# Deeper read-ahead of the expert value blocks, with reordered spare homes and later loads of the attention key and value weights

A Trainium2 kernel in raw Bass, reviewed for correctness before it was run.

## The reference

~~~python
import math
import jax, jax.numpy as jnp
from jax import lax
import numpy as np
D_MODEL = 1024
BATCH = 1
SEQ = 256
DEPTH = 2
CHUNK = 64
N_MIXERS = 2
N_CONV_LAYERS = (DEPTH + 1) // 2
N_MLA_LAYERS = DEPTH // 2
CONV_WIDTH = 31
MLA_HEADS = 8
MLA_NOPE = 128
MLA_ROPE = 64
MLA_V = 128
MLA_Q_RANK = 384
MLA_KV_RANK = 256
ROPE_THETA = 10000.0
Q_BLOCK = 128
PEER_HEADS = 8
PEER_N_KEYS = 128
PEER_N_EXPERTS = PEER_N_KEYS * PEER_N_KEYS
PEER_D_QUERY = 256
PEER_TOPK = 16
PEER_TOKEN_BLOCK = 128
LN_EPS = 1e-5
RMS_EPS = 1e-6
DEEPNORM_ALPHA = (2 * DEPTH) ** 0.25
DEEPNORM_BETA = (8 * DEPTH) ** -0.25
kernel_name = 'hybrid_conv_mla_peer_deepnorm'
def layer_norm(x, g, b):
    xf = x.astype(jnp.float32)
    mu = jnp.mean(xf, axis=-1, keepdims=True)
    var = jnp.mean(jnp.square(xf - mu), axis=-1, keepdims=True)
    y = (xf - mu) * lax.rsqrt(var + LN_EPS)
    return (y * g.astype(jnp.float32) + b.astype(jnp.float32)).astype(x.dtype)
def rms_norm(x, g):
    xf = x.astype(jnp.float32)
    y = xf * lax.rsqrt(jnp.mean(jnp.square(xf), axis=-1, keepdims=True) + RMS_EPS)
    return (y * g.astype(jnp.float32)).astype(x.dtype)
def rope_tables(positions):
    inv = 1.0 / (ROPE_THETA ** (jnp.arange(0, MLA_ROPE, 2, dtype=jnp.float32) / MLA_ROPE))
    ang = positions.astype(jnp.float32)[..., None] * inv
    return jnp.cos(ang), jnp.sin(ang)
def rotary(t, cos, sin):
    half = t.shape[-1] // 2
    t1, t2 = t[..., :half], t[..., half:]
    cos = cos.astype(t.dtype)
    sin = sin.astype(t.dtype)
    return jnp.concatenate([t1 * cos - t2 * sin, t2 * cos + t1 * sin], axis=-1)
def conv_module(x, w_in, b_in, w_dw, b_dw, ln_g, ln_b, w_out, b_out):
    h = x @ w_in + b_in
    a, gate = jnp.split(h, 2, axis=-1)
    h = a * jax.nn.sigmoid(gate)
    h = lax.conv_general_dilated(
        h, w_dw[:, None, :], window_strides=(1,), padding=[(CONV_WIDTH - 1, 0)],
        dimension_numbers=('NWC', 'WIO', 'NWC'), feature_group_count=D_MODEL) + b_dw
    h = jax.nn.silu(layer_norm(h, ln_g, ln_b))
    return h @ w_out + b_out
def mla_mixer(x, cos, sin, w_in, q_norm, kv_norm, w_uq, w_uk, w_uv, w_out):
    B, S, _ = x.shape
    c = x @ w_in
    c_q = rms_norm(c[..., :MLA_Q_RANK], q_norm)
    c_kv = rms_norm(c[..., MLA_Q_RANK:MLA_Q_RANK + MLA_KV_RANK], kv_norm)
    k_rope = rotary(c[..., MLA_Q_RANK + MLA_KV_RANK:], cos, sin)
    q = (c_q @ w_uq).reshape(B, S, MLA_HEADS, MLA_NOPE + MLA_ROPE)
    q_nope = q[..., :MLA_NOPE]
    q_rope = rotary(q[..., MLA_NOPE:], cos[:, :, None, :], sin[:, :, None, :])
    k_nope = (c_kv @ w_uk).reshape(B, S, MLA_HEADS, MLA_NOPE)
    v = (c_kv @ w_uv).reshape(B, S, MLA_HEADS, MLA_V)
    scale = (MLA_NOPE + MLA_ROPE) ** -0.5
    nb = S // Q_BLOCK
    key_chunk = jnp.arange(S) // CHUNK
    def to_blocks(t):
        return t.reshape(B, nb, Q_BLOCK, *t.shape[2:]).swapaxes(0, 1)
    def attend(args):
        qn, qr, start = args
        s = (jnp.einsum('bqhd,bkhd->bhqk', qn, k_nope)
             + jnp.einsum('bqhr,bkr->bhqk', qr, k_rope)).astype(jnp.float32) * scale
        q_chunk = (start + jnp.arange(Q_BLOCK)) // CHUNK
        mask = key_chunk[None, :] <= q_chunk[:, None]
        s = jnp.where(mask, s, jnp.finfo(jnp.float32).min)
        p = jax.nn.softmax(s, axis=-1).astype(v.dtype)
        return jnp.einsum('bhqk,bkhd->bqhd', p, v)
    starts = jnp.arange(nb, dtype=jnp.int32) * Q_BLOCK
    o = lax.map(attend, (to_blocks(q_nope), to_blocks(q_rope), starts))
    o = o.swapaxes(0, 1).reshape(B, S, MLA_HEADS * MLA_V)
    return o @ w_out
def peer(x, w_q, sub_keys, u, v):
    B, S, D = x.shape
    T = B * S
    xt = x.reshape(T, D)
    q = (xt @ w_q).reshape(T, PEER_HEADS, 2, PEER_D_QUERY // 2)
    s = jnp.einsum('thpd,pnd->thpn', q, sub_keys).astype(jnp.float32)
    sv, si = lax.top_k(s, PEER_TOPK)
    cand = sv[:, :, 0, :, None] + sv[:, :, 1, None, :]
    cv, ci = lax.top_k(cand.reshape(T, PEER_HEADS, PEER_TOPK * PEER_TOPK), PEER_TOPK)
    i1 = jnp.take_along_axis(si[:, :, 0, :], ci // PEER_TOPK, axis=-1)
    i2 = jnp.take_along_axis(si[:, :, 1, :], ci % PEER_TOPK, axis=-1)
    experts = (i1 * PEER_N_KEYS + i2).reshape(T, PEER_HEADS * PEER_TOPK)
    gates = jax.nn.softmax(cv, axis=-1).reshape(T, PEER_HEADS * PEER_TOPK).astype(x.dtype)
    nb = T // PEER_TOKEN_BLOCK
    def expert_block(args):
        xb, eb, gb = args
        ub = jnp.take(u, eb, axis=0)
        a = jax.nn.gelu(jnp.einsum('td,tkd->tk', xb, ub), approximate=False) * gb
        vb = jnp.take(v, eb, axis=0)
        return jnp.einsum('tk,tkd->td', a, vb)
    y = lax.map(expert_block, (xt.reshape(nb, PEER_TOKEN_BLOCK, D),
                               experts.reshape(nb, PEER_TOKEN_BLOCK, -1),
                               gates.reshape(nb, PEER_TOKEN_BLOCK, -1)))
    return y.reshape(B, S, D)
def setup_inputs(seed: int = 0) -> dict:
    key = jax.random.key(seed)
    ks = jax.random.split(key, 32)
    f32 = jnp.float32
    D, L, Lc, Lm = D_MODEL, DEPTH, N_CONV_LAYERS, N_MLA_LAYERS
    nrm = lambda k, shape, s: jax.random.normal(k, shape, f32) * s
    gain = lambda k, shape: 1.0 + 0.02 * jax.random.normal(k, shape, f32)
    x = jax.random.normal(ks[0], (BATCH, SEQ, D), f32)
    offsets = jax.random.randint(ks[1], (BATCH, 1), 0, 4096, dtype=jnp.int32)
    positions = offsets + jnp.arange(SEQ, dtype=jnp.int32)[None, :]
    return {
        'x': x,
        'positions': positions,
        'conv_w_in': nrm(ks[2], (Lc, D, 2 * D), D ** -0.5),
        'conv_b_in': nrm(ks[3], (Lc, 2 * D), 0.02),
        'conv_w_dw': nrm(ks[4], (Lc, CONV_WIDTH, D), CONV_WIDTH ** -0.5),
        'conv_b_dw': nrm(ks[5], (Lc, D), 0.02),
        'conv_ln_g': gain(ks[6], (Lc, D)),
        'conv_ln_b': nrm(ks[7], (Lc, D), 0.02),
        'conv_w_out': nrm(ks[8], (Lc, D, D), D ** -0.5 * DEEPNORM_BETA),
        'conv_b_out': nrm(ks[9], (Lc, D), 0.02),
        'mla_w_in': nrm(ks[10], (Lm, D, MLA_Q_RANK + MLA_KV_RANK + MLA_ROPE), D ** -0.5),
        'mla_q_norm': gain(ks[11], (Lm, MLA_Q_RANK)),
        'mla_kv_norm': gain(ks[12], (Lm, MLA_KV_RANK)),
        'mla_w_uq': nrm(ks[13], (Lm, MLA_Q_RANK, MLA_HEADS * (MLA_NOPE + MLA_ROPE)), MLA_Q_RANK ** -0.5),
        'mla_w_uk': nrm(ks[14], (Lm, MLA_KV_RANK, MLA_HEADS * MLA_NOPE), MLA_KV_RANK ** -0.5),
        'mla_w_uv': nrm(ks[15], (Lm, MLA_KV_RANK, MLA_HEADS * MLA_V), MLA_KV_RANK ** -0.5 * DEEPNORM_BETA),
        'mla_w_out': nrm(ks[16], (Lm, MLA_HEADS * MLA_V, D), (MLA_HEADS * MLA_V) ** -0.5 * DEEPNORM_BETA),
        'peer_w_q': nrm(ks[17], (L, D, PEER_HEADS * PEER_D_QUERY), D ** -0.5),
        'peer_sub_keys': nrm(ks[18], (L, 2, PEER_N_KEYS, PEER_D_QUERY // 2), (PEER_D_QUERY // 2) ** -0.5),
        'peer_u': nrm(ks[19], (L, PEER_N_EXPERTS, D), D ** -0.5),
        'peer_v': nrm(ks[20], (L, PEER_N_EXPERTS, D), DEEPNORM_BETA),
        'ln1_g': gain(ks[21], (L, D)),
        'ln1_b': nrm(ks[22], (L, D), 0.02),
        'ln2_g': gain(ks[23], (L, D)),
        'ln2_b': nrm(ks[24], (L, D), 0.02),
    }
def reference(x, positions, conv_w_in, conv_b_in, conv_w_dw, conv_b_dw, conv_ln_g, conv_ln_b,
              conv_w_out, conv_b_out, mla_w_in, mla_q_norm, mla_kv_norm, mla_w_uq, mla_w_uk,
              mla_w_uv, mla_w_out, peer_w_q, peer_sub_keys, peer_u, peer_v,
              ln1_g, ln1_b, ln2_g, ln2_b):
    cos, sin = rope_tables(positions)
    for i in range(DEPTH):
        j = i // N_MIXERS
        if i % N_MIXERS == 0:
            mix = conv_module(x, conv_w_in[j], conv_b_in[j], conv_w_dw[j], conv_b_dw[j],
                              conv_ln_g[j], conv_ln_b[j], conv_w_out[j], conv_b_out[j])
        else:
            mix = mla_mixer(x, cos, sin, mla_w_in[j], mla_q_norm[j], mla_kv_norm[j],
                            mla_w_uq[j], mla_w_uk[j], mla_w_uv[j], mla_w_out[j])
        x = layer_norm(DEEPNORM_ALPHA * x + mix, ln1_g[i], ln1_b[i])
        ff = peer(x, peer_w_q[i], peer_sub_keys[i], peer_u[i], peer_v[i])
        x = layer_norm(DEEPNORM_ALPHA * x + ff, ln2_g[i], ln2_b[i])
    return x
_drawn_inputs = setup_inputs
def setup_inputs(seed=0):
    import zlib
    import numpy as np
    out = dict(_drawn_inputs(seed))
    spreads = {}
    factors = {'mla_q_norm': 8.0, 'mla_kv_norm': 8.0}
    for name, (base, spread) in spreads.items():
        noise = np.random.default_rng([zlib.crc32(name.encode()), seed]).standard_normal(out[name].shape)
        drawn = base * np.exp(spread * noise) if base else spread * noise
        out[name] = __import__('jax').numpy.asarray(drawn.astype(out[name].dtype))
    for name, factor in factors.items():
        out[name] = (out[name] * factor).astype(out[name].dtype)
    return out
~~~

## The kernel before

This version passed the check below.

Parts that the change does not touch are left out, as marked.

~~~python
from contextlib import ExitStack
import concourse.bass as bass
from concourse import mybir
F32 = mybir.dt.float32
F32R = mybir.dt.float32r
F16 = mybir.dt.float16
I32 = mybir.dt.int32
U32 = mybir.dt.uint32
ACT = mybir.ActivationFunctionType
ALU = mybir.AluOpType
AX = mybir.AxisListType
P = 128
D = 1024
T = 256
HALVES = T // P
KD = D // P
DEPTH = 2
ALPHA = float((2 * DEPTH) ** 0.25)
LN_EPS = 1e-5
RMS_EPS = 1e-6
TAPS = 31
PAD = TAPS - 1
ROW = PAD + T + 2
PE_CHUNKS = (5, 6)
POOL_CHUNK = 7
DIAG_LOADS = 4
DIAG_AT = (3, 5, 7, 9, 11, 13)
ROWS_AT, COPY_AT = 20, 20
LANES = ((0, 1), (2, 3))
SHARED, SHARED_TAPS = 4, 22
AHEAD = 12
GLU_AT = {28: 2, 42: 3, 56: 4, 70: 5, 84: 6, 98: 7}
PRODUCTS = 6
GROUPS = 4
PER_GROUP = KD // GROUPS
HEADS = 8
NOPE, ROPE = 128, 64
Q_RANK, KV_RANK = 384, 256
KQ, KKV = Q_RANK // P, KV_RANK // P
CHUNK = 64
SCALE = float((NOPE + ROPE) ** -0.5)
MASKED = -1e30
PH = 8
NKEYS = 128
TOPK = 16
HP = 2 * PH
LOWEST = -3.0e38
RING = 3
BANKS = 4
EARLY = 40
EXP_AT = 27
PICK_LOWS = (25, 31)
TALL, WIDE = 4, 4
CANDS = TALL * TOPK + (TOPK - TALL) * WIDE
BATCH = 8
BATCHES = T // BATCH
PER_BATCH = 2
GATE_SCALE = 2.0 ** 15
assert EARLY + PER_BATCH * BATCHES <= NKEYS
OUT_HIGHS = (0, 1, 2, 3, 4, 5, 7, 8)
OUT_LAG, OUT_WHOLE, OUT_TURN = 2, 2, 3
ANGLES_AT = (16, 24, 32, 40)
TRIG_AT = 56
WEIGHTS_AT = (94, 98, 102, 106, 110, 114)
STREAM = [("conv_in", 2 * KD), ("conv_out", KD), ("wq0", HP), ("u0", NKEYS), ("v0", NKEYS),
          ("mla_in", KQ + KKV + 1), ("mla_out", KD), ("wq1", HP), ("u1", NKEYS), ("v1", NKEYS)]
FIRST, BLOCKS = {}, {}
_g = 0
for _name, _n in STREAM:
    FIRST[_name], BLOCKS[_name] = _g, _n
    _g += _n
LEAD = {"wq0": 4, "mla_in": KQ + KKV + 1, "wq1": 4}
LEAD_COLS = 512
PROJECTED = {"wq0": KD}
PROJECTED["u0"] = PROJECTED["wq0"] + HP - LEAD["wq0"]
PROJECTED["wq1"] = PROJECTED["u0"] + NKEYS
PROJECTED["u1"] = PROJECTED["wq1"] + HP - LEAD["wq1"]
PARTS = 2
PART = KD // PARTS
X_PARTS = 4
X_PART = KD // X_PARTS
SPLITS_BEFORE = [X_PARTS + HALVES * GROUPS + HALVES * PARTS * _n for _n in range(2 * DEPTH - 1)]
C_BIN, C_BDW, C_LNG, C_LNB, C_TAPS = 0, 2 * KD, 3 * KD, 4 * KD, 5 * KD
CONV_COLS = 5 * KD + KD * TAPS
M_FREQ = KQ + KKV
MLA_COLS = KQ + KKV + 1
LN_ROWS = [3, 2, 2, 2]
TAIL = 8
TURN_AFTER = 2
GROW_FROM, GROW_EVERY = 72, 9
FAR = {}
def far(name, n, slot):
    FAR[FIRST[name] + n] = slot
for _n, _room in enumerate((91, 99, 107, 44, 52)):
    far("conv_out", RING + _n, _room)
for _n, _room in enumerate((64, 75, 83, 0)):
    far("wq0", _n, _room)
V_FAR = (32, 40, 48, 56, 64, 0, 8, 16, 24)
for _layer in range(DEPTH):
    for _i in range(GROW_FROM, NKEYS + (LEAD["mla_in"] if _layer == 0 else 0)):
        _k = (_i - GROW_FROM) % (len(V_FAR) + RING)
        if _k < len(V_FAR):
            far(f"v{_layer}", _i, V_FAR[_k])
for _n, _room in enumerate((74, 82, 90, 12, 100)):
    far("mla_out", RING + _n, _room)
for _n, _room in enumerate((112, 120, 0, 20)):
    far("wq1", _n, _room)
OUT_LOWS_POOL = [FIRST["conv_out"] + _n for _n in (1, 2, 3, 4, 5, 7)]
USED_BEFORE = {}
_last = {}
for _c in range(_g):
    _home = ("far", FAR[_c]) if _c in FAR else _c % RING
    if _home in _last and (_c not in FAR or _last[_home] >= _c - 2 * (len(V_FAR) + RING)):
        USED_BEFORE[_c] = _last[_home] + 1
    _last[_home] = _c
def last_high(c):
    n = c - FIRST["v0"] if c < FIRST["mla_in"] else c - FIRST["v1"]
    return c + RING + max(0, n - GROW_FROM + 1) // GROW_EVERY
def bank_of(n):
    return (n + RING) % BANKS
def gated_tokens(n):
    return min(T, BATCH * ((n - EARLY) // PER_BATCH + 1))
def program(nc, x_rows, x_cols, positions, conv_par, diag, mla_par, ln_par, keys, w_uq, w_uk, w_uv,
            blocks, out):
    with ExitStack() as ctx:
        def sb(name, shape, dtype=F32):
            return ctx.enter_context(nc.sbuf_tensor(name, shape, dtype))
        def sem(name):
            return ctx.enter_context(nc.semaphore(name))
        big_at = -(-nc.sbuf_base // 32) * 32
        big = sb("big", [P, NKEYS, T])
        far_homes = nc.alloc_sbuf_tensor_at("far_homes", [P, NKEYS, T], F32R, offset=big_at)
        raw = sb("raw", [P, RING, D])
        high = sb("high", [P, RING, D], F32R)
        low = sb("low", [P, RING, D], F32R)
        xT_high = sb("xT_high", [P, KD, T], F32R)
        xT_low = sb("xT_low", [P, KD, T], F32R)
        x = sb("x", [P, HALVES, D])
        aux = sb("aux", [P, 3 * D])
        iota = sb("iota", [P, P])
        ident = sb("ident", [P, P])
        ones = sb("ones", [P, P])
        index2 = sb("index2", [P, BATCHES, 2, BATCH, 2], F16)
        gate2 = sb("gate2", [P, BATCHES, 2, BATCH, 2], F16)
        iota16 = sb("iota16", [P, P], F16)
        warm = sb("warm", [P, 4])
        stats = sb("stats", [P, 64])
        mla_p = sb("mla_p", [P, MLA_COLS])
        work = ctx.enter_context(nc.psum_tensor("work", [P, 4, 512], F32))
        y = ctx.enter_context(nc.psum_tensor("y", [P, 4, 512], F32))
        def room(slot, width, dtype=None):
            flat = big[:].rearrange("p b t -> p (b t)")[:, slot * T:slot * T + width]
            return flat if dtype is None else flat.bitcast(dtype)
        xT_in = room(0, KD * T).rearrange("p (k t) -> p k t", k=KD)
        conv_p = room(8, CONV_COLS)
# ... lines 156 to 159 left out
        row_stats = room(10, 64)
        diagonals = room(60, len(PE_CHUNKS) * TAPS * P).rearrange("p (c m) -> p c m", m=TAPS * P)
        products = room(0, PRODUCTS * T).rearrange("p (s t) -> p s t", t=T)
        pool_sums = room(40, 2 * T).rearrange("p (s t) -> p s t", s=2)
# ... lines 164 to 205 left out
        att_st = room(72, 64)
        uq_w = room(74, 12 * KQ * P).rearrange("p (j k c) -> p j k c", k=KQ, c=P)
        uk_w = room(92, HEADS * KKV * P).rearrange("p (j k c) -> p j k c", k=KKV, c=P)
        uv_w = room(100, KKV * D).rearrange("p (k n) -> p k n", n=D)
        k_masked = room(108, 2 * T).rearrange("p (q t) -> p q t", q=2)
        landed = [sem(f"block_landed_{s}") for s in range(RING)]
# ... lines 212 to 218 left out
        first_low = sem("first_half_block_low")
        diag_in = [sem(f"diagonals_in_{c}") for c in range(len(PE_CHUNKS))]
        conv_par_in = sem("conv_parameters_in")
        keys_in = sem("keys_in")
        x_in = sem("x_in")
        ln_in = [sem(f"ln_rows_in_{n}") for n in range(2 * DEPTH)]
        w_uq_in = sem("query_weights_in")
        w_ukv_in = sem("key_and_value_weights_in")
        mla_par_in = sem("mla_parameters_in")
        consts = sem("constants_made")
        pool_fill = sem("pool_fill")
        a_high = sem("a_high_made")
        a_low = sem("a_low_made")
        x_ready = [sem("x_half_0_normalised"),
                   sem("x_half_1_normalised")]
# ... lines 234 to 411 left out
        def _(pe):
            def wait_low(c):
                pe.wait_ge(low_made[c % RING], c // RING + 1)
            def project_block(name, c, splits=None, release=False):
# ... lines 416 to 418 left out
                if name[0] == "u":
                    out_ = work[:, bank_of(c - first), 0:T]
                    if c >= first + BANKS:
                        pe.wait_ge(emptied, c - BANKS + 1 - first + PROJECTED[name])
                elif name == "conv_in":
                    out_ = work[:, c % BANKS, 0:T]
                    if c >= BANKS:
                        chunk, gate = divmod(c - BANKS, 2)
                        pe.wait_ge(emptied if gate else glu_ok, chunk + 1)
                else:
                    out_ = work[:, c % RING, 0:T]
                    full = first + LEAD.get(name, 0)
# ... lines 431 to 433 left out
                for k in range(KD):
                    if splits is not None and k % X_PART == 0:
                        wait_xT(splits + k // X_PART)
                        if k == 0:
                            pe.wait_ge(first_low, 1)
                        elif k == PART:
                            wait_low(c)
                    cols = slice(k * P, (k + 1) * P)
                    for n, (w, m) in enumerate(((w_high, xT_high), (w_high, xT_low), (w_low, xT_high))):
                        mm = nc.tensor.matmul(out_, w[:, cols], m[:, k, :],
                                              start=(k == 0 and n == 0),
                                              stop=(k == KD - 1 and n == 2))
                    if release and k == RING - 1:
                        mm.then_inc(xT_free, 1)
                mm.then_inc(block_used, 1)
            def project(name, lo=0, hi=None, splits=None):
                first = FIRST[name]
                for c in range(first + lo, first + (hi or BLOCKS[name])):
                    project_block(name, c, splits if c == first else None)
            def lead(name, norm, h, blocks, width, out_):
                rows = slice(h * P, (h + 1) * P)
                for m in blocks:
                    c = FIRST[name] + m
# ... lines 457 to 459 left out
                    for n_in in range(D // width):
                        k = (m - blocks[0]) * (D // width) + n_in
                        if k % PART == 0:
                            wait_xT(SPLITS_BEFORE[norm] + PARTS * h + k // PART + 1)
                        cols = slice(n_in * width, (n_in + 1) * width)
                        for n, (a, w) in enumerate(((xT_high, w_high), (xT_high, w_low), (xT_low, w_high))):
                            mm = nc.tensor.matmul(out_, a[:, k, rows], w[:, cols],
                                                  start=(k == 0 and n == 0),
                                                  stop=(k == KD - 1 and n == 2))
                    if h == HALVES - 1:
                        mm.then_inc(block_used, 1)
                return mm
            def turn_rows(dst, src, n):
                for j in range(n):
                    cols = slice(j * P, (j + 1) * P)
                    mm = nc.tensor.transpose(dst[:, cols], src[:, cols], ident[:])
                return mm
            def combine_block(a_slot, c, start, stop, halves=range(HALVES), sides=range(2)):
                w_high, w_low = high_at(c), low_at(c)
                for h in halves:
                    rows = slice(h * P, (h + 1) * P)
                    for n, (a, v) in enumerate(((xT_high, w_high), (xT_high, w_low), (xT_low, w_high))):
                        for m in sides:
                            mm = nc.tensor.matmul(y[:, 2 * h + m, :], a[:, a_slot, rows],
                                                  v[:, m * 512:(m + 1) * 512],
                                                  start=(start and n == 0), stop=(stop and n == 2))
                if HALVES - 1 in halves and 1 in sides:
                    mm.then_inc(block_used, 1)
                return mm
            def combine_second_half(part, norm, blocks, turn_after, wait_block=None):
                for n in blocks:
                    if wait_block is not None:
                        wait_block(n)
                    mm = part(n, (1,), (0,))
                mm.then_inc(y_left, 1)
                for i, n in enumerate(blocks):
                    if i == turn_after and norm < 2 * DEPTH - 1:
                        turn_half(norm, 0)
                    part(n, (1,), (1,))
            def combine_tail(first, norm, wait_block, whole, wait_half=None):
                def part(n, halves, sides=range(2)):
                    return combine_block(n, first + n, whole and n == 0, n == TAIL - 1, halves, sides)
                for n in range(TAIL):
                    wait_block(first + n)
# ... lines 504 to 506 left out
            def turn_half(n, h):
                for k in range(KD):
                    if h == 0 and k == 0:
                        pe.wait_ge(x_ready[0], n + 1)
                    elif h == 1 and k % PART == 0:
                        pe.wait_ge(x_ready[1], PARTS * n + k // PART + 1)
                    mm = nc.tensor.transpose(work[:, 2 * h + k // 4, (k % 4) * P:(k % 4 + 1) * P],
# ... lines 514 to 532 left out
            for c, k in enumerate(PE_CHUNKS):
                pe.wait_ge(glu_ok, k + 1)
                pe.wait_ge(diag_in[c], 16 * DIAG_LOADS)
                for w in range(TAPS):
                    mm = nc.tensor.matmul(y[:, c, 0:T], diagonals[:, c, w * P:(w + 1) * P],
                                          padded[:, k, w:w + T], start=(w == 0), stop=(w == TAPS - 1))
                    if c == 1 and w == ROWS_AT:
                        pe.wait_ge(emptied, KD)
                        pe.wait_ge(glu_ok, KD)
# ... lines 542 to 552 left out
            pe.wait_ge(pe_conv_ok, 2)
            to_rows(PE_CHUNKS[1]).then_inc(rows_mm, 1)
            def wait_conv(c):
                n = c - FIRST["conv_out"]
                wait_low(c)
                if n % PER_GROUP == 0:
                    wait_xT(X_PARTS + n // PER_GROUP + 1)
                if n in (2, 4):
                    to_columns(1, n // 2 - 1)
            def wait_conv_half(n):
                if n % PER_GROUP == 0:
                    wait_xT(X_PARTS + GROUPS + n // PER_GROUP + 1)
            to_columns(0, 0)
            to_columns(0, 1)
            combine_tail(FIRST["conv_out"], 0, wait_conv, True, wait_conv_half)
            for layer in range(DEPTH):
                if layer == 1:
                    latents, keys_ = range(0, 4), range(4, LEAD["mla_in"])
                    lead("mla_in", 1, 0, latents, LEAD_COLS, y[:, 0, :]).then_inc(lead_mm, 1)
                    turn_half(1, 1)
                    lead("mla_in", 1, 1, latents, LEAD_COLS, y[:, 2, :])
                    lead("mla_in", 1, 0, keys_, KV_RANK, y[:, 1, 0:KV_RANK]).then_inc(lead_mm, 1)
                    pe.wait_ge(q_rows_ok, 1)
                    turn_rows(work[:, 0, :], lat_rows[:, 0, 0:LEAD_COLS], 4).then_inc(lat_turned, 1)
                    lead("mla_in", 1, 1, keys_, KV_RANK, y[:, 3, 0:KV_RANK])
                    pe.wait_ge(q_rows_ok, 2)
                    turn_rows(work[:, 1, :], lat_rows[:, 1, 0:LEAD_COLS], 4).then_inc(lat_turned, 1)
                    pe.wait_ge(kv_rows_ok, 1)
                    turn_rows(y[:, 0, :], lat_rows[:, 0, LEAD_COLS:], KKV).then_inc(lat_turned, 1)
                    pe.wait_ge(lat_q_ok, 2)
                    pe.wait_ge(w_uq_in, 16 * 3)
                    for j in range(12 + HEADS):
                        if j >= 4:
                            pe.wait_ge(small_ok, j - 3)
                        if j == 2:
                            pe.wait_ge(kv_rows_ok, 2)
                            turn_rows(y[:, 2, :], lat_rows[:, 1, LEAD_COLS:], KKV).then_inc(lat_turned, 1)
                        if j == 12:
                            pe.wait_ge(lat_kv_ok, 2)
                            pe.wait_ge(w_ukv_in, 16 * 3)
                        w, chunks, k0 = (uq_w[:, j], KQ, 0) if j < 12 else (uk_w[:, j - 12], KKV, KQ)
                        for k in range(chunks):
                            mm = nc.tensor.matmul(work[:, j % 4, 0:T], w[:, k, :], latent_n[:, k0 + k, :],
                                                  start=(k == 0), stop=(k == chunks - 1))
                        mm.then_inc(small_mm, 1)
                    def att_scores(h):
                        if h >= 2:
                            pe.wait_ge(att_m, h - 1)
                        for q in range(HALVES):
                            n = (q + 1) * P
                            cols = slice(q * P, q * P + n)
                            rows = slice(q * P, (q + 1) * P)
                            nc.tensor.matmul(work[:, h % 2, cols], queries[:, 4 + h, rows],
                                             keys_n[:, h, 0:n], start=True, stop=False)
                            mm = nc.tensor.matmul(work[:, h % 2, cols], q_turned[:, h // 2, rows],
                                                  k_masked[:, h % 2, 0:n], start=False, stop=True)
                        mm.then_inc(att_s, 1)
                    def att_out(h):
                        pe.wait_ge(att_p, h + 1)
                        if h >= 1:
                            pe.wait_ge(att_c, h)
                        for q in range(3):
                            mm = nc.tensor.transpose(work[:, 2, q * P:(q + 1) * P],
                                                     probs[:, h % 2, q * P:(q + 1) * P], ident[:])
                        mm.then_inc(att_t, 1)
                    def att_mix(h):
                        pe.wait_ge(att_c, h + 1)
                        if h == 0:
                            pe.wait_ge(value_ok[0], 1)
                            pe.wait_ge(value_ok[1], 1)
                        if h >= 1:
                            pe.wait_ge(att_l, h)
                        for q, key, start, stop in ((0, 0, True, True), (1, 0, True, False), (1, 1, False, True)):
                            mm = nc.tensor.matmul(work[:, 3, q * P:(q + 1) * P],
                                                  values[:, key, h * P:(h + 1) * P],
                                                  probsT[:, h % 2, (q + key) * P:(q + key + 1) * P],
                                                  start=start, stop=stop)
                        mm.then_inc(att_o, 1)
                    pe.wait_ge(small_ok, 12 + HEADS)
# ... lines 632 to 634 left out
                    for h in range(HALVES):
                        for m in range(2):
                            for k in range(KKV):
                                mm = nc.tensor.matmul(y[:, 2 * h + m, :],
                                                      latent_n[:, KQ + k, h * P:(h + 1) * P],
                                                      uv_w[:, k, m * 512:(m + 1) * 512],
                                                      start=(k == 0), stop=(k == KKV - 1))
                        mm.then_inc(value_mm, 1)
# ... lines 643 to 649 left out
                    for h in range(HEADS):
# ... lines 651 to 653 left out
                        if h >= OUT_LAG:
                            k = h - OUT_LAG
                            wait_head(k)
                            out_part(k, (0, 1) if k < OUT_WHOLE else (0,))
                        att_mix(h)
                    wait_head(HEADS - 2)
# ... lines 660 to 679 left out
                for h in range(HALVES):
                    for j in range(HP):
                        if j % 4 == 0 and h == 1:
                            pe.wait_ge(score_ok, 8 * layer + j // 4 + 1)
                        mm = nc.tensor.matmul(y[:, j // 4, (j % 4) * P:(j % 4 + 1) * P],
# ... lines 685 to 696 left out
                def spread(b):
# ... lines 698 to 703 left out
                    for t in range(BATCH):
                        cols = slice(t % 4 * NKEYS, (t % 4 + 1) * NKEYS)
                        for part in range(2):
                            token = slice(t * NKEYS, (t + 1) * NKEYS)
                            mm = nc.tensor.matmul(y[:, 2 * q + t // 4, cols], onehots[:, q, 2, token],
                                                  onehots[:, q, part, token],
# ... lines 710 to 712 left out
                for c in range(u0 + EARLY, u0 + NKEYS):
                    project_block(f"u{layer}", c, release=(c == u0 + NKEYS - 1))
                    b, odd = divmod(c - u0 - EARLY, PER_BATCH)
                    if odd and b < BATCHES:
                        spread(b)
                pe.wait_ge(gated, batches_before(layer + 1))
# ... lines 719 to 721 left out
                def wait_both(c):
                    wait_low(c)
                    pe.wait_ge(a_low, c + 1 - first + NKEYS * layer)
                for c in range(first, end_of[v] - TAIL):
                    wait_both(c)
# ... lines 727 to 729 left out
        def _(act):
            A = nc.scalar.activation
# ... lines 732 to 751 left out
            def ln_rows(n, rows=None):
                for r in rows or range(LN_ROWS[n]):
                    act.dma_start(aux[:, r * D:(r + 1) * D],
                                  ln_par[n, r:r + 1, :].to_broadcast([P, D])).then_inc(ln_in[n], 16)
# ... lines 756 to 772 left out
            def round_x(part):
                ks = slice(X_PART * part, X_PART * (part + 1))
                act.wait_ge(xT_in_ok[part], 16)
                A(xT_high[:, ks, :], xT_in[:, ks, :], ACT.Copy).then_inc(xT_hi_ok, 1)
# ... lines 777 to 794 left out
            for t in range(2 * KD):
# ... lines 796 to 803 left out
                make_high(t + RING)
            for n in range(len(DIAG_AT), DIAG_LOADS * len(PE_CHUNKS)):
                load_diagonals(n)
            for h in range(HALVES):
# ... lines 808 to 815 left out
            for w in range(TAPS):
# ... lines 817 to 820 left out
                if w >= PRODUCTS:
                    act.wait_ge(pool_step, 1 if w == PRODUCTS else max(2, w - PRODUCTS - 1))
                bias = conv_p[:, C_BDW + POOL_CHUNK:C_BDW + POOL_CHUNK + 1] if w == 0 else 0.0
                A(products[:, w % PRODUCTS, :], padded[:, POOL_CHUNK, w:w + T], ACT.Identity,
                  bias=bias, scale=tap(POOL_CHUNK, w)).then_inc(product_ok, 1)
# ... lines 826 to 832 left out
            def silu(h, g):
# ... lines 834 to 840 left out
                act.wait_ge(silu_ok, GROUPS * h + g + 1)
                ks = slice(PER_GROUP * g, PER_GROUP * (g + 1))
                A(xT_high[:, ks, h * P:(h + 1) * P], group_bank(h, g), ACT.Copy).then_inc(xT_hi_ok, 1)
            for h in range(HALVES):
                for g in range(GROUPS):
                    silu(h, g)
                    if g == 1 or (h, g) == (0, 3):
                        make_high(rounded[0])
            highs_to(FIRST["wq0"] + LEAD["wq0"] - 1)
            for layer in range(DEPTH):
                if layer == 1:
# ... lines 852 to 876 left out
                    for j in range(12 + HEADS):
                        act.wait_ge(small_mm, j + 1)
                        dst = queries[:, j, :] if j < 12 else keys_n[:, j - 12, :]
                        A(dst, work[:, j % 4, 0:T], ACT.Copy).then_inc(small_ok, 1)
                    def exps(h):
                        act.wait_ge(att_m, h + 1)
                        for q in range(HALVES):
                            cols = slice(q * P, q * P + (q + 1) * P)
                            n = 4 * (h % 2) + q
                            mm = A(probs[:, h % 2, cols], probs[:, h % 2, cols], ACT.Exp,
# ... lines 887 to 906 left out
                for h in range(HALVES):
                    if h == 0:
                        act.wait_ge(lead_mm, (1, 4)[layer])
                    else:
                        act.wait_ge(block_used, full)
                    A(lead_rows[:, h, :], y[:, 2 * h, :], ACT.Copy).then_inc(lead_copied, 1)
# ... lines 913 to 926 left out
                    A(scores[:, 4 * n:4 * n + 4, :].rearrange("p j n -> p (j n)"), y[:, n % 4, :],
                      ACT.Copy).then_inc(score_ok, 1)
                def gelu(n):
                    bank = work[:, bank_of(n), 0:T]
                    if n < EARLY:
                        A(big[:, n, :], bank, ACT.Gelu).then_inc(emptied, 1)
                        return
                    here = gated_tokens(n)
                    if here < T:
                        A(big[:, n, here:T], bank[:, here:T], ACT.Gelu)
                    A(bank[:, 0:here], bank[:, 0:here], ACT.Gelu).then_inc(late_ok, 1)
                def split_after(c):
                    act.wait_ge(block_used, c + 1)
                    make_high(c + RING)
                for n in range(EARLY):
                    if n == EXP_AT:
                        act.wait_ge(expo_in, layer + 1)
                        A(cand_v, cand_v, ACT.Exp).then_inc(expo_ok, 1)
                    gelu(n)
                    if n + 1 < EARLY:
                        split_after(u0 + n + 1)
                act.wait_ge(chosen_ok, layer + 1)
                split_after(u0 + EARLY)
                def place(b):
                    done = EARLY + PER_BATCH * b
                    act.wait_ge(spread_ok, batches_before(layer) + b + 1)
                    A(big[:, done:, b * BATCH:(b + 1) * BATCH], spread_gates(b)[:, done:, :],
                      ACT.Copy, scale=1.0 / GATE_SCALE).then_inc(placed, 1)
                for n in range(EARLY, NKEYS - 1):
                    gelu(n)
                    b, odd = divmod(n - EARLY, PER_BATCH)
                    if odd and b < BATCHES:
                        place(b)
                    if n + 1 < NKEYS - 1:
                        split_after(u0 + n + 1)
                v0 = FIRST[f"v{layer}"]
                def a_hi(c):
                    A(xT_high[:, (c - v0) % KD, :], big[:, c - v0, :], ACT.Copy).then_inc(a_high, 1)
                def mla_weights(n):
                    if n < 3:
                        js = slice(4 * n, 4 * n + 4)
                        act.wait_ge(a_low, 74 + 18)
                        act.dma_start(uq_w[:, js], w_uq[:, js]).then_inc(w_uq_in, 16)
                    elif n < 5:
                        js = slice(4 * (n - 3), 4 * (n - 3) + 4)
                        act.wait_ge(a_low, 92 + 8)
                        act.dma_start(uk_w[:, js], w_uk[:, js]).then_inc(w_ukv_in, 16)
                    else:
                        act.wait_ge(a_low, 100 + 8)
                        act.dma_start(uv_w, w_uv).then_inc(w_ukv_in, 16)
                act.wait_ge(gated, batches_before(layer + 1))
                act.wait_ge(xT_free, layer + 1)
                for c in range(v0, v0 + RING):
                    a_hi(c)
                split_after(u0 + NKEYS - 1)
                gelu(NKEYS - 1)
                ln_rows(2 * layer + 1)
                if layer == 0:
                    for dst, src in ((pos_i, positions.to_broadcast([P, T])), (mla_p[:], mla_par)):
                        act.dma_start(dst, src).then_inc(mla_par_in, 16)
                act.wait_ge(emptied, PROJECTED[f"u{layer}"] + NKEYS)
                end = end_of[f"v{layer}"]
                for c in range(v0, end - TAIL):
                    if layer == 0 and c == v0 + TRIG_AT:
                        act.wait_ge(ang_ok, 1)
                        A(sinT[0:P // 2], angle[0:P // 2], ACT.Sin)
                        A(sinT[P // 2:P], angle[P // 2:P], ACT.Sin, scale=-1.0)
                        A(cosT, turns, ACT.Sin).then_inc(trig_ok, 1)
                    if layer == 0 and c - v0 in WEIGHTS_AT:
                        mla_weights(WEIGHTS_AT.index(c - v0))
                    act.wait_ge(block_used, c + 1)
                    a_hi(c + RING)
                    highs_to(last_high(c))
                for c in range(end - TAIL + RING, end):
                    a_hi(c)
                highs_to(end - 1)
                if layer + 1 < DEPTH:
                    highs_to(FIRST["mla_in"] + 3)
                    norm_and_split(2 * layer + 1, end_of["mla_in"] - 1)
                else:
                    for h in range(HALVES):
                        std(2 * layer + 1, h)
        @block.vector
        def _(dve):
            V = nc.vector
            count = [0]
            def step(ins):
                count[0] += 1
                ins.then_inc(v_step, 1)
                dve.wait_ge(v_step, count[0])
            def step_before(ins):
                count[0] += 1
                ins.then_inc(v_step, 1)
                if count[0] > 1:
                    dve.wait_ge(v_step, count[0] - 1)
            def low_stage(a, b):
                for c in range(a, b):
                    make_low(dve, V, c)
            def layer_norm(n, h, end, bias_in=False):
                xs, ys = x[:, h, :], y[:, 2 * h:2 * h + 2, :].rearrange("p b n -> p (b n)")
                sides = [slice(m * D // 2, (m + 1) * D // 2) for m in range(2)]
                def add(cols):
                    if bias_in:
                        return V.tensor_tensor(xs[:, cols], xs[:, cols], ys[:, cols], ALU.add)
                    return V.scalar_tensor_tensor(xs[:, cols], xs[:, cols], ALPHA, ys[:, cols],
                                                  ALU.mult, ALU.add)
                def measure(m):
                    return V.bn_stats(stats[:, 12 * h + 6 * m:12 * h + 6 * m + 6], xs[:, sides[m]])
                def centre(cols):
                    step(V.scalar_tensor_tensor(xs[:, cols], xs[:, cols], stats[:, 24 + 2 * h:25 + 2 * h],
                                                aux[:, 0:D][:, cols], ALU.subtract, ALU.mult))
                def scale(cols):
                    V.scalar_tensor_tensor(xs[:, cols], xs[:, cols], stats[:, 32 + h:33 + h],
                                           aux[:, D:2 * D][:, cols], ALU.mult,
                                           ALU.add).then_inc(x_ready[h], 1)
                whole = slice(0, D)
                if h == 0:
                    dve.wait_ge(ln_in[n], 16 * LN_ROWS[n])
                    dve.wait_ge(y_half, n + 1)
                    step(add(whole))
                    measure(0)
                else:
                    dve.wait_ge(y_left, n + 1)
                    step(add(sides[0]))
# ... lines 1051 to 1055 left out
                V.tensor_scalar(stats[:, 28 + h:29 + h], stats[:, 25 + 2 * h:26 + 2 * h], LN_EPS,
                                None, ALU.add).then_inc(var_ok, 1)
                centre(whole if h == 0 else sides[0])
                dve.wait_ge(std_ok, HALVES * n + h + 1)
                step(V.reciprocal(stats[:, 32 + h:33 + h], stats[:, 30 + h:31 + h]))
                if h == 0:
                    scale(whole)
                else:
                    scale(sides[0])
                    centre(sides[1])
                    scale(sides[1])
            def split_xT(n, h):
                for part in range(PARTS):
                    dve.wait_ge(xT_hi_ok, SPLITS_BEFORE[n] + PARTS * h + part + 1)
                    at = (slice(None), slice(PART * part, PART * (part + 1)), slice(h * P, (h + 1) * P))
                    V.tensor_tensor(xT_low[at],
                                    work[:, 2 * h + part, :].rearrange("p (k t) -> p k t", t=P),
# ... lines 1073 to 1219 left out
            def combine(layer):
                v0, end = FIRST[f"v{layer}"], end_of[f"v{layer}"]
                def a_lo(c):
                    dve.wait_ge(a_high, c - v0 + NKEYS * layer + 1)
                    V.tensor_tensor(xT_low[:, (c - v0) % KD, :], big[:, c - v0, :],
                                    xT_high[:, (c - v0) % KD, :].bitcast(F32),
                                    ALU.subtract).then_inc(a_low, 1)
                for c in range(v0, v0 + RING):
                    a_lo(c)
# ... lines 1229 to 1483 left out
TWO_PI_PARTS = _two_pi_parts()
def kernel(x, positions, conv_w_in, conv_b_in, conv_w_dw, conv_b_dw, conv_ln_g, conv_ln_b,
# ... lines 1486 to 1523 left out
    mla_in = np.concatenate([moving(np.concatenate(
        [w[:, :Q_RANK], np.tile(w[:, r0:r0 + half], 2), np.tile(w[:, r0 + half:r0 + ROPE], 2)], axis=1)),
# ... lines 1526 to 1535 left out
    mla_par = np.concatenate([per_channel(arr["mla_q_norm"][0]), per_channel(arr["mla_kv_norm"][0]),
                              np.tile(freq, 4)[:, None]], axis=1)
# ... lines 1538 to 1563 left out
    aps = {k: nc.dram_tensor(k, v.shape, mybir.dt.from_np(v.dtype), kind="ExternalInput").ap()
           for k, v in ins.items()}
    out = nc.dram_tensor("out", (HALVES, P, D), F32, kind="ExternalOutput").ap()
# ... lines 1567 to 1572 left out
~~~

## The change

The change lets rounding of the value stream run further ahead of the matmuls. Spare homes in `big` come into use from block 63 instead of 72, and the lead grows by one block in every eight instead of nine. The homes are taken in the order in which the activations free them, with slots 64 to 71 used only at the end of each cycle. The key and value up-projection weights leave the busy stream and load after the first PEER norm, as two DMAs instead of three.

~~~diff
--- before.py
+++ after.py
@@ -60,9 +60,9 @@
 OUT_HIGHS = (0, 1, 2, 3, 4, 5, 7, 8)
 OUT_LAG, OUT_WHOLE, OUT_TURN = 2, 2, 3
 ANGLES_AT = (16, 24, 32, 40)
 TRIG_AT = 56
-WEIGHTS_AT = (94, 98, 102, 106, 110, 114)
+WEIGHTS_AT = (94, 100, 106)
 STREAM = [("conv_in", 2 * KD), ("conv_out", KD), ("wq0", HP), ("u0", NKEYS), ("v0", NKEYS),
           ("mla_in", KQ + KKV + 1), ("mla_out", KD), ("wq1", HP), ("u1", NKEYS), ("v1", NKEYS)]
 FIRST, BLOCKS = {}, {}
 _g = 0
@@ -86,22 +86,25 @@
 MLA_COLS = KQ + KKV + 1
 LN_ROWS = [3, 2, 2, 2]
 TAIL = 8
 TURN_AFTER = 2
-GROW_FROM, GROW_EVERY = 72, 9
+GROW_FROM, GROW_EVERY = 63, 8
 FAR = {}
 def far(name, n, slot):
     FAR[FIRST[name] + n] = slot
 for _n, _room in enumerate((91, 99, 107, 44, 52)):
     far("conv_out", RING + _n, _room)
 for _n, _room in enumerate((64, 75, 83, 0)):
     far("wq0", _n, _room)
-V_FAR = (32, 40, 48, 56, 64, 0, 8, 16, 24)
+V_FAR = (0, 8, 16, 24, 32, 40, 48, 56)
+V_FAR_LATE = 64
 for _layer in range(DEPTH):
     for _i in range(GROW_FROM, NKEYS + (LEAD["mla_in"] if _layer == 0 else 0)):
-        _k = (_i - GROW_FROM) % (len(V_FAR) + RING)
+        _k = (_i - GROW_FROM) % (len(V_FAR) + RING + 1)
         if _k < len(V_FAR):
             far(f"v{_layer}", _i, V_FAR[_k])
+        elif _k == len(V_FAR) + RING:
+            far(f"v{_layer}", _i, V_FAR_LATE)
 for _n, _room in enumerate((74, 82, 90, 12, 100)):
     far("mla_out", RING + _n, _room)
 for _n, _room in enumerate((112, 120, 0, 20)):
     far("wq1", _n, _room)
@@ -109,9 +112,9 @@
 USED_BEFORE = {}
 _last = {}
 for _c in range(_g):
     _home = ("far", FAR[_c]) if _c in FAR else _c % RING
-    if _home in _last and (_c not in FAR or _last[_home] >= _c - 2 * (len(V_FAR) + RING)):
+    if _home in _last and (_c not in FAR or _last[_home] >= _c - 2 * (len(V_FAR) + RING + 1)):
         USED_BEFORE[_c] = _last[_home] + 1
     _last[_home] = _c
 def last_high(c):
     n = c - FIRST["v0"] if c < FIRST["mla_in"] else c - FIRST["v1"]
@@ -588,9 +591,9 @@
                             pe.wait_ge(kv_rows_ok, 2)
                             turn_rows(y[:, 2, :], lat_rows[:, 1, LEAD_COLS:], KKV).then_inc(lat_turned, 1)
                         if j == 12:
                             pe.wait_ge(lat_kv_ok, 2)
-                            pe.wait_ge(w_ukv_in, 16 * 3)
+                            pe.wait_ge(w_ukv_in, 16 * 2)
                         w, chunks, k0 = (uq_w[:, j], KQ, 0) if j < 12 else (uk_w[:, j - 12], KKV, KQ)
                         for k in range(chunks):
                             mm = nc.tensor.matmul(work[:, j % 4, 0:T], w[:, k, :], latent_n[:, k0 + k, :],
                                                   start=(k == 0), stop=(k == chunks - 1))
@@ -962,19 +965,15 @@
                 v0 = FIRST[f"v{layer}"]
                 def a_hi(c):
                     A(xT_high[:, (c - v0) % KD, :], big[:, c - v0, :], ACT.Copy).then_inc(a_high, 1)
                 def mla_weights(n):
-                    if n < 3:
-                        js = slice(4 * n, 4 * n + 4)
-                        act.wait_ge(a_low, 74 + 18)
-                        act.dma_start(uq_w[:, js], w_uq[:, js]).then_inc(w_uq_in, 16)
-                    elif n < 5:
-                        js = slice(4 * (n - 3), 4 * (n - 3) + 4)
-                        act.wait_ge(a_low, 92 + 8)
-                        act.dma_start(uk_w[:, js], w_uk[:, js]).then_inc(w_ukv_in, 16)
-                    else:
-                        act.wait_ge(a_low, 100 + 8)
-                        act.dma_start(uv_w, w_uv).then_inc(w_ukv_in, 16)
+                    js = slice(4 * n, 4 * n + 4)
+                    act.wait_ge(a_low, 74 + 18)
+                    act.dma_start(uq_w[:, js], w_uq[:, js]).then_inc(w_uq_in, 16)
+                def key_weights():
+                    act.wait_ge(a_low, 100 + 8)
+                    act.dma_start(uk_w, w_uk).then_inc(w_ukv_in, 16)
+                    act.dma_start(uv_w, w_uv).then_inc(w_ukv_in, 16)
                 act.wait_ge(gated, batches_before(layer + 1))
                 act.wait_ge(xT_free, layer + 1)
                 for c in range(v0, v0 + RING):
                     a_hi(c)
@@ -1002,8 +1001,9 @@
                 highs_to(end - 1)
                 if layer + 1 < DEPTH:
                     highs_to(FIRST["mla_in"] + 3)
                     norm_and_split(2 * layer + 1, end_of["mla_in"] - 1)
+                    key_weights()
                 else:
                     for h in range(HALVES):
                         std(2 * layer + 1, h)
         @block.vector
~~~

## The check

The check is the build for the chip, then a run in the instruction-level simulator with its race detector on. The run must end, and the outputs must be finite and agree with the reference within bounds. The ways it can end:

A. it passes
B. a data race: two accesses to the same memory (SBUF, PSUM or DRAM) that nothing orders, a PSUM bank conflict among them
C. a semaphore race: a wait that different increments can meet, or an increment or clear that is not ordered with a wait and can change what the wait sees
D. deadlock or hang: instructions wait on each other for ever, whether the build finds the cycle, the simulator stops, or the run times out
E. NaN or inf turns up in an output or on the way
F. wrong values: finite, but they differ from the reference by more than the check allows
G. a read of memory that was never written or still holds another tile's data, or an access out of bounds
H. the build refuses the kernel: no space, an operand or instruction that the hardware rules do not allow, or a check of the builder such as low-precision accumulation
I. the chip stops the program with an error

## The review, before the run

**Weights: closed.**
- `w_ukv_in` now receives two DMA increments of 16, and PE waits `16 * 2` at `j == 12`. That wait covers `uk_w` and also `uv_w`, which is read later. The Trainium skill's DMA page says only the full count proves that data has landed, and the full count is what is awaited.
- `w_uq_in` still gets three DMAs against `16 * 3`, one per entry of `WEIGHTS_AT`.
- `key_weights()` writes slots 92–107 after `act.wait_ge(a_low, 100 + 8)`. Layer 0 reaches 128, so this cannot block. It runs once, under `layer + 1 < DEPTH`, and ACT reaches it without needing PE's `j == 12`.
- The whole `uk_w` view covers the same bytes as the two former slices.

**Home cycle: closed.**
- The period is 8 + 3 + 1 = 12, as before, and the `USED_BEFORE` window is still 24.
- The three ring blocks of a cycle are consecutive, so each residue of `c % RING` occurs once.
- In steady state block b needs b-12 used. At n = 119 the lead gives b = 129, which needs 118 blocks of this stream used, and 120 are known.

**First use of a home.**
- Block 63 goes to slot 0 at n = 60 and block 70 to slot 56 at n = 67. Both homes have been read out by then.
- Block 74 goes to slots 64–71 at n = 70. `block_used` proves `a_lo` only through 70.
- If the high half is the first four slots, ACT writes 64–67 safely. DVE's low write to 68–71 then comes after its own `a_lo(71)`, likely behind a wait that covers that read. This is thin but probably sound.

**`mla_in` homes.** Blocks 128–130 now sit at 40, 48 and 56, and 131–133 in the ring. Formerly the spare homes were 24, 32 and 40. `lat_rows` is written while the second-half lead still reads these weights, so it must not lie in 40–63. Its room is not shown. The later homes at 0, 12 and 20 suggest low slots, but this stays a race risk.

**Trig.** The ACT reads at n = 56 are of `angle` and `turns`, which lie in `aux`, not in the spare homes.

**Least trusted: `last_high` at the end of the stream.** It returns `c + RING + max(0, n - GROW_FROM + 1) // GROW_EVERY`, with no upper bound. ACT calls `highs_to(last_high(c))` for every c up to `end - TAIL - 1`, that is n = 119.
- Before: 119 + 3 + 48 // 9 = 127, exactly the last value block.
- After, n = 117: 117 + 3 + 55 // 8 = 126.
- After, n = 118: 118 + 3 + 56 // 8 = 128.
- After, n = 119: 119 + 3 + 57 // 8 = 129.

In layer 0, blocks 128 and 129 are the first two `mla_in` blocks. They have homes in `FAR`, so running past the end is useful there.

In layer 1, `v1` is the last entry of `STREAM`. The stream holds 582 blocks, 0 to 581, and 128 past `v1` is block 582, which does not exist. `make_high(582)` would presumably wait on `landed[0]` for a 195th load, and only 194 are issued on that slot.

ACT would stop at n = 118 after `a_hi` of 121. PE would then starve for `a_high`/`a_low` at block 122, and DVE would wait with it. Only a clamp inside `highs_to` or `make_high`, and in DVE's matching code, prevents this. None is visible in `last_high` or at the call, and the old constants never needed one.

A related risk is on DVE. `low_stage(a, b)` takes explicit ranges. If a later stage starts at `FIRST["mla_in"]`, the lows of 128 and 129 would be made twice in layer 0.

**Numerics.** The arithmetic is unchanged. Only homes and timing move.

Chances: A 33%, B 10%, C 2%, D 46%, E 1%, F 3%, G 2%, H 3%, I 0%.

Forecast: D

## The result

The version deadlocked.

~~~text
DeadlockException: Deadlock detected!
simulate(): machine quiescent with 37 timeline(s) still parked — deadlock:
  core 0 I-15480: parked on DeviceAcquire { device: Engine { engine: PE, component: WAIT_STAGE }, role: OTHER, parts: DeviceParts { mask: 65535, mode: 0 } }
  core 0 I-15480: parked on SemWait { wait: SyncWait { sync_type: semaphore, id: 131, ant_name: Some("a_low_made"), wait_mode: sem_ge_imm, wait_value: Some(251), wait_reg: None }, receive_overhead_ns: 29 }
  core 0 I-15481: parked on DeviceAcquire { device: Engine { engine: PE, component: WAIT_STAGE }, role: OTHER, parts: DeviceParts { mask: 65535, mode: 0 } }
  core 0 I-15482: parked on DeviceAcquire { device: Engine { engine: PE, component: WAIT_STAGE }, role: OTHER, parts: DeviceParts { mask: 65535, mode: 0 } }
  core 0 I-15483: parked on DeviceAcquire { device: Engine { engine: PE, component: WAIT_STAGE }, role: OTHER, parts: DeviceParts { mask: 65535, mode: 0 } }
  core 0 I-15484: parked on DeviceAcquire { device: Engine { engine: PE, component: WAIT_STAGE }, role: OTHER, parts: DeviceParts { mask: 65535, mode: 0 } }
  core 0 I-15485: parked on DeviceAcquire { device: Engine { engine: PE, component: WAIT_STAGE }, role: OTHER, parts: DeviceParts { mask: 65535, mode: 0 } }
  core 0 I-15487: parked on DeviceAcquire { device: Engine { engine: PE, component: WAIT_STAGE }, role: OTHER, parts: DeviceParts { mask: 65535, mode: 0 } }
  core 0 I-1800: parked on SemWait { wait: SyncWait { sync_type: semaphore, id: 132, ant_name: Some("x_half_0_normalised"), wait_mode: sem_ge_imm, wait_value: Some(4), wait_reg: None }, receive_overhead_ns: 0 }
  core 0 I-18969: parked on SemWait { wait: SyncWait { sync_type: semaphore, id: 100, ant_name: Some("block_landed_0"), wait_mode: sem_ge_imm, wait_value: Some(3120), wait_reg: None }, receive_overhead_ns: 8 }
  core 0 I-18971: parked on DeviceAcquire { device: Engine { engine: Activation, component: WAIT_STAGE }, role: OTHER, parts: DeviceParts { mask: 65535, mode: 0 } }
  core 0 I-18973: parked on DeviceAcquire { device: Engine { engine: Activation, component: WAIT_STAGE }, role: OTHER, parts: DeviceParts { mask: 65535, mode: 0 } }
  core 0 I-18974: parked on DeviceAcquire { device: Engine { engine: Activation, component: WAIT_STAGE }, role: OTHER, parts: DeviceParts { mask: 65535, mode: 0 } }
  core 0 I-18975: parked on DeviceAcquire { device: Engine { engine: Activation, component: WAIT_STAGE }, role: OTHER, parts: DeviceParts { mask: 65535, mode: 0 } }
[cut]
~~~

## The repair

A later version passed the same check. Against the failing version:

~~~diff
--- before.py
+++ after.py
@@ -112,19 +112,19 @@
 USED_BEFORE = {}
 _last = {}
 for _c in range(_g):
     _home = ("far", FAR[_c]) if _c in FAR else _c % RING
     if _home in _last and (_c not in FAR or _last[_home] >= _c - 2 * (len(V_FAR) + RING + 1)):
         USED_BEFORE[_c] = _last[_home] + 1
     _last[_home] = _c
 def last_high(c):
     n = c - FIRST["v0"] if c < FIRST["mla_in"] else c - FIRST["v1"]
-    return c + RING + max(0, n - GROW_FROM + 1) // GROW_EVERY
+    return min(_g - 1, c + RING + max(0, n - GROW_FROM + 1) // GROW_EVERY)
 def bank_of(n):
     return (n + RING) % BANKS
 def gated_tokens(n):
     return min(T, BATCH * ((n - EARLY) // PER_BATCH + 1))
 def program(nc, x_rows, x_cols, positions, conv_par, diag, mla_par, ln_par, keys, w_uq, w_uk, w_uv,
             blocks, out):
     with ExitStack() as ctx:
         def sb(name, shape, dtype=F32):
             return ctx.enter_context(nc.sbuf_tensor(name, shape, dtype))
~~~

## Why

**The fault.** `last_high` says how far ACT may round ahead, and it has no upper bound:

`return c + RING + max(0, n - GROW_FROM + 1) // GROW_EVERY`

The change moved `GROW_FROM, GROW_EVERY` from `72, 9` to `63, 8`, so the result now passes the end of the last stream.

**The arithmetic.** `STREAM` adds up to 16 + 8 + 16 + 128 + 128 + 6 + 8 + 16 + 128 + 128 = 582 blocks, numbered 0 to 581. `FIRST["v1"]` is 454. With n counted from there:

- Old constants, n = 119: 119 + 3 + 48 // 9 = 127. That is block 581, exactly the last.
- New constants, n = 117: 117 + 3 + 55 // 8 = 126.
- New constants, n = 118: 118 + 3 + 56 // 8 = 128. That is block 582, which does not exist.

In layer 0 the same overrun lands on the first `mla_in` blocks, which exist. That layer got through: the PE wait in the message has a value that only layer 1 reaches.

**The message.** Block 582 falls in ring slot 582 % 3 = 0. It would be block number 194 there, counting from 0, so its landing needs 16 × 195 = 3120. The tool prints `block_landed_0` with `wait_value: Some(3120)`. Blocks 0, 3, ..., 579 are 194 blocks, worth 3104 at most. The instructions numbered just after that waiter are parked on the Activation engine.

**Code order.** In ACT's layer-1 loop, the trip for n = 118 runs `act.wait_ge(block_used, c + 1)`, then `a_hi(c + RING)` for block 121, then `highs_to(last_high(c))`, where it stops. The activation of block 122 is rounded only in the next trip, which never starts.

DVE's `a_lo` for block 122 needs `a_high` at 122 + 128 + 1 = 251. PE's wait for the same block needs `a_low` at 122 + 1 + 128 = 251, which is the printed PE wait. So PE waits for DVE, DVE for ACT, and ACT for a load with no source. There is no cycle at the root, only one wait that nothing can meet. The wait on `x_half_0_normalised` for 4 is a wait for the last layer norm, which comes after the stalled product.

**The repair.** Its one changed line is `return min(_g - 1, c + RING + max(0, n - GROW_FROM + 1) // GROW_EVERY)`. At n = 118 and 119 the answer becomes 581, so ACT never asks for a missing block and goes on to `a_hi` of block 122. This is a cure: the impossible request is gone, and layer 0, where the largest value is block 168 + 129 = 297, is unaffected.

The new `V_FAR` order, `V_FAR_LATE`, the `USED_BEFORE` window, `WEIGHTS_AT`, `key_weights()` and the `16 * 2` wait all stay in the version that passed. They have nothing to do with the fault.

**Not settled.** The bodies of `highs_to` and `make_high`, the code that issues the block loads, and DVE's combine loop are left out, and the list of parked timelines is cut. The evidence does not show whether DVE also asked for block 582, or was only starved of `a_high`.

## On a chip

Yes, by the code shown: `STREAM` has no block 582 to load, so the semaphore would not reach 3120 and ACT, then DVE and PE, would stop there. The Trainium skill's page on debugging hangs lists unsatisfiable semaphore waits among the causes of hangs at kernel level, so a timeout is to be expected; no chip run is shown.

## The review in hindsight

The review was right in letter and in cause. The deciding step was to put the last trips into `last_high` under both sets of constants: "After, n = 118: 118 + 3 + 56 // 8 = 128". It then noticed that `v1` ends `STREAM`. Its prediction of a 195th load on `landed[0]`, and of PE starving at block 122, matches the printed 3120 and 251.

The home-cycle check was right for what it tested, but narrow. That paragraph says "At n = 119 the lead gives b = 129" and tests only whether the home is free. It does not ask there whether block 129 exists in layer 1; the later section does.

The side suspicions did not bear out. The repaired version passes with the new `mla_in` homes at 40, 48 and 56, and with no line of DVE's own code changed.

## What to carry to other kernels

When a change makes a read-ahead start earlier or grow faster, evaluate the look-ahead formula at the last trips of every stream that uses it, and compare it with the last item that exists. Old constants can land exactly on the end and so hide a missing clamp, as 127 did here. A stream followed by more work can tolerate an overrun that the final stream cannot. For each wait on a landing semaphore, count the loads that can raise it.
